# A change to a kernel

A Trainium2 kernel in Tile. Each change is traced through the code before it is run; then its result is given, and at the end why.

## The inputs

From the reference program:

~~~python
D_MODEL = 1024
BATCH = 1
SEQ = 256
DEPTH = 2
GRID_W = 64
ROPE_THETA = 10000.0
EPS = 1e-6
Q_BLOCK = 128
MLA_HEADS = 8
MLA_Q_LORA = 256
MLA_KV_LORA = 128
MLA_NOPE = 64
MLA_ROPE = 32
MLA_V = 64
MLA_QK = MLA_NOPE + MLA_ROPE
GQA_HEADS = 8
GQA_KV_HEADS = 2
GQA_HEAD_DIM = 64
POOL_WINDOWS = (2, 4, 8, 16)
POOL_GROUPS = 4
POOL_GROUP = 128
POOL_WIDTH = POOL_GROUPS * POOL_GROUP
N_BRANCH = 3
MLA_OUT = MLA_HEADS * MLA_V
GQA_OUT = GQA_HEADS * GQA_HEAD_DIM
D_FF = 2816
CONV_W = 3
IN_SIZES = (MLA_Q_LORA, MLA_KV_LORA, MLA_ROPE,
            GQA_HEADS * GQA_HEAD_DIM, GQA_KV_HEADS * GQA_HEAD_DIM, GQA_KV_HEADS * GQA_HEAD_DIM,
            POOL_WIDTH, N_BRANCH * D_MODEL)
IN_WIDTH = (MLA_Q_LORA + MLA_KV_LORA + MLA_ROPE
            + (GQA_HEADS + 2 * GQA_KV_HEADS) * GQA_HEAD_DIM
            + POOL_WIDTH + N_BRANCH * D_MODEL)
PLE_DIM = 256
HEAD_DIM = 64
DIFF_HEADS = 4
DSA_HEADS = 8
IDX_HEADS = 8
IDX_DIM = 64
TOPK_MAX = 256
N_GROUPS = 4
D_EXPERT = 256
def setup_inputs(seed=0):
    out = dict(first_inputs(seed))
    for name, value in second_inputs(seed + 1).items():
        if name != "x":
            out[name + "_2"] = value
    return out
def setup_inputs(seed=0):
    import zlib
    import numpy as np
    out = dict(_drawn_inputs(seed))
    spreads = {}
    factors = {'mla_q_norm_g': 2.944,
     'mla_q_head_g': 2.921,
     'mla_k_head_g': 2.713,
     'gqa_q_head_g': 3.018,
     'gqa_k_head_g': 2.96,
     'ffn_conv_b': 2.801,
     'diff_subln_g_2': 8.0,
     'ln1_g_2': 2.866,
     'ln1_b_2': 2.937,
     'b_route_group_2': 8.0,
     'b_route_expert_2': 8.0,
     'ln2_g_2': 3.539,
     'ln2_b_2': 3.038}
    for name, (base, spread) in spreads.items():
        noise = np.random.default_rng([zlib.crc32(name.encode()), seed]).standard_normal(out[name].shape)
        drawn = base * np.exp(spread * noise) if base else spread * noise
        out[name] = __import__('jax').numpy.asarray(drawn.astype(out[name].dtype))
    for name, factor in factors.items():
        out[name] = (out[name] * factor).astype(out[name].dtype)
    return out
~~~

## The kernel

This version passes the check below. Parts that the changes do not touch are left out, as marked.

~~~python
import math
from contextlib import ExitStack, nullcontext
import numpy as np
import concourse.bass as bass
import concourse.tile as tile
from concourse import mybir
F32 = mybir.dt.float32
F32R = mybir.dt.float32r
I32 = mybir.dt.int32
AF = mybir.ActivationFunctionType
ALU = mybir.AluOpType
AX = mybir.AxisListType
PSUM = bass.MemoryType.PSUM
P = 128
S = 256
D = 1024
DEPTH = 2
# ... lines 18 to 22 left out
CAP = 32
TOPK = 64
C_ID, C_CM, C_TRI, C_IOTA, C_THR = 0, 128, 512, 640, 672
C_CCM, C_SSM, C_CCG, C_SSG, C_INVF, C_EDGE, C_OWN = 680, 744, 808, 936, 1064, 1080, 1144
C_N = 1148
T_AN, T_FN, T_PS, T_CW, T_CB, T_QN, T_KVN, T_SUB, T_LG, T_LB = 0, 8, 16, 20, 152, 196, 198, 199, 200, 208
# ... lines 29 to 31 left out
WIDE = {"w_in": (D, 4768), "mla_w_uq": (256, 768), "mla_w_ukv": (128, 1024), "w_branch_mla": (512, D),
        "w_branch_gqa": (512, D), "w_branch_pool": (512, D), "w_out": (D, D), "ffn_w_up": (D, 2 * DFF),
        "ffn_w_down": (DFF, D), "w_in_2": (D, 5704), "w_branch_diff_2": (512, D), "w_branch_dsa_2": (512, D),
        "w_out_2": (D, D)}
BLOCKS = {n: [(0, D, 2)] for n in ("w_out", "w_out_2", "ffn_w_down")}
# ... lines 37 to 43 left out
class Merge:
# ... lines 45 to 47 left out
    def gate(self, b, cb):
        def f():
            net = self.net
            g = self.g[b, cb] = net.big([P, 4, S], name="gate")
            def done(j, ps):
                net.nc.scalar.activation(g[:, 2 * j:2 * j + 2], ps, AF.Tanh, scale=0.5)
            net.proj_feat(self.xf, self.wg, 8, self.c0 + 1024 * b + 512 * cb, done)
        return f
    def add(self, b, cb):
        def f():
# ... lines 58 to 60 left out
            first, last = b == self.order[0], b == self.order[-1]
            if first:
                self.m[cb] = net.big([P, 4, S], name="m")
            if last and self.parts is None:
                self.parts = net.new_h()
            def done(j, ps):
                g = self.g[b, cb][:, 2 * j:2 * j + 2]
                m = self.m[cb][:, 2 * j:2 * j + 2]
                if first:
                    nc.vector.scalar_tensor_tensor(m, g, 1.0, ps, op0=ALU.add, op1=ALU.mult)
                    return
                u = net.t2([P, 2, S])
                nc.vector.scalar_tensor_tensor(u, g, 1.0, ps, op0=ALU.add, op1=ALU.mult)
                nc.gpsimd.tensor_add(m, m, u)
                if last:
                    hh, ll = (p[:, 4 * cb + 2 * j:4 * cb + 2 * j + 2] for p in self.parts)
                    nc.scalar.activation(hh, m, AF.Copy, scale=0.5)
                    nc.vector.scalar_tensor_tensor(ll, m, 0.5, hh.bitcast(F32), op0=ALU.mult, op1=ALU.subtract)
            net.proj_feat(lambda k: (o[0][:, k], o[1][:, k]), w, 4, 512 * cb, done)
        return f
class Net:
    def __init__(self, ctx, tc, ins, out, ring=6, hl=4, nb4=13, dbg=None):
        self.tc, self.nc, self.i, self.out, self.dbg = tc, tc.nc, ins, out, dbg or {}
# ... lines 84 to 86 left out
        self.hl = pool("hl", hl)
        self.b4 = pool("b4", nb4)
        self.b2 = pool("b2", 10)
        self.xp = pool("xp", 1)
        self.tp = pool("tp", 2)
        self.acc = pool("acc", 4, space=PSUM)
        self.w = pool("w", 4, space=PSUM)
        self.n = 0
# ... lines 95 to 102 stand in the diff
    def big(self, shape, dt=F32, name="b"):
        return self.b4.tile(shape, dt, tag="b4", name=self.nm(name))
    def tmp(self, tag, shape, dt=F32, bufs=None):
        return self.tp.tile(shape, dt, tag=tag, name=self.nm(tag), **({"bufs": bufs} if bufs else {}))
    def small(self, shape):
        n = math.prod(shape[1:]) * 4
        assert n in (256, 512)
        return self.tmp(f"s{n}", shape, bufs={256: 7, 512: 10}[n])
    def t2(self, shape, dt=F32):
        return self.b2.tile(shape, dt, tag="b2", name=self.nm("t2"))
    def pacc(self):
        return self.acc.tile([P, 512], F32, tag="acc", name=self.nm("acc"))
    def pw(self):
        return self.w.tile([P, 512], F32, tag="w", name=self.nm("w"))
    def load_raw(self, src, shape):
        t = self.ring.tile([P, 2048], F32, tag="ring", name=self.nm("ring"))
# ... lines 119 to 121 left out
    def load(self, src):
        if self.ahead:
            want, v = self.ahead.pop(0)
            assert want == src, (want, src)
            return v
        return self.load_raw(self.block(src), src[2::2])
    def block(self, src):
        (name, l), k0, nk, c0, n = src
        rows, cols = WIDE[name]
        assert (c0, n, nk) in BLOCKS[name], (name, c0, n, nk)
        at = (l * cols + c0) * rows + k0 * P * n
        ap = self.i[name]
        return bass.AP(tensor=ap.tensor, offset=ap.offset + at, ap=[[nk * n, P], [1, nk * n]])
    def load_ahead(self, srcs):
        for src in srcs:
            self.ahead.append((src, self.load_raw(self.block(src), src[2::2])))
    def new_parts(self):
# ... lines 139 to 144 stand in the diff
        out = []
        step = -(-a // -(-a * per // 1024))
        for k in range(0, a, step):
            m = min(step, a - k)
            hv, lv = (t[:, :m * per].rearrange("p (a b) -> p a b", a=m) for t in self.new_parts())
            nc.scalar.copy(hv, v[:, k:k + m])
# ... lines 151 to 156 stand in the diff
        mm(out, a[0], b[1], start=False, stop=False)
        mm(out, a[1], b[0], start=False, stop=stop)
    def flush(self):
        todo, self.todo = self.todo, []
        for f in todo:
            f()
    def proj_tok(self, xs, w, nk, c0, n, done):
        acc = [self.pacc() for _ in range(2)]
        step = min(4, nk)
        for k0 in range(0, nk, step):
            u = self.unit((w, k0, step, c0, n))
# ... lines 168 to 173 left out
    def proj_feat(self, x, w, nk, c0, done):
        n = 2048 // nk
        for c in range(0, 512, n):
            u = self.unit((w, 0, nk, c0 + c, n))
# ... lines 178 to 182 left out
    def feat_pair(self, ps, x, u, c, cut=1):
        n = S // cut
        for t in range(cut):
            for f in range(2):
                for k in range(len(u)):
                    wt = [part[:, c + f * P:c + (f + 1) * P] for part in u[k]]
                    self.mm3(ps[:, f * S + t * n:f * S + (t + 1) * n], wt, [v[:, t * n:(t + 1) * n] for v in x(k)],
                             k == 0, k == len(u) - 1)
    def proj_full(self, xs, srcs, nu, done):
        acc = [[self.pacc() for _ in range(2)] for _ in range(2)]
# ... lines 193 to 198 left out
    def full_step(self, acc, xs, srcs, steps, nu):
        us = [self.unit(srcs(i)) for i in steps]
        for t in range(2):
            for i, u in zip(steps, us):
                for c in range(2):
                    for k in range(2):
                        wt = [part[:, c * 512:(c + 1) * 512] for part in u[k]]
                        self.mm3(acc[t][c], xs(2 * i + k, t), wt, i == 0 and k == 0, i == nu - 1 and k == 1)
    def to_parts(self, hh, ll, ps, scale=None):
        nc = self.nc
        if scale is None:
            nc.scalar.copy(hh, ps)
            nc.vector.tensor_sub(ll, ps, hh.bitcast(F32))
            return
        if not isinstance(ps, list):
            hh, ll, ps, scale = [hh], [ll], [ps], [scale]
        for h, p, s in zip(hh, ps, scale):
            nc.scalar.activation(h, p, AF.Identity, scale=s)
        for h, lo, p, s in zip(hh, ll, ps, scale):
            nc.vector.scalar_tensor_tensor(lo, p, s, h.bitcast(F32), op0=ALU.mult, op1=ALU.subtract)
    def new_h(self):
        h = self.xp.tile([P, 8, S], F32R, tag="hH", name=self.nm("hH"))
        lo = self.xp.tile([P, 8, S], F32R, tag="hL", name=self.nm("hL"))
        return h, lo
    def transpose_x(self, src, gcol=None):
        nc = self.nc
        hh, ll = self.new_h()
        for t in range(2):
            sl = slice(t * P, (t + 1) * P)
            for j in range(2):
                ps = self.pw().rearrange("p (a b) -> p a b", a=4)
                for a in range(4):
                    c = 4 * j + a
                    nc.tensor.transpose(ps[:, a], src(t)[:, c * P:(c + 1) * P], self.ident)
                if gcol is None:
                    self.to_parts(hh[:, 4 * j:4 * j + 4, sl], ll[:, 4 * j:4 * j + 4, sl], ps)
                else:
                    self.to_parts([hh[:, 4 * j + a, sl] for a in range(4)], [ll[:, 4 * j + a, sl] for a in range(4)],
                                  [ps[:, a] for a in range(4)], [gcol[:, 4 * j + a:4 * j + a + 1] for a in range(4)])
        return hh, ll
    def rms_transpose(self, gcol):
        nc = self.nc
        xn = []
        for t in range(2):
            ss = self.tmp("ss", [P, 2], bufs=2)
            rs = self.tmp("rs", [P, 1], bufs=2)
# ... lines 245 to 251 left out
            for n in range(2):
                sl = slice(n * 512, (n + 1) * 512)
# ... lines 254 to 261 left out
        self.ident = c[:, C_ID:C_ID + P]
# ... lines 263 to 275 left out
        r = self.cp.tile([P, R_N], F32, tag="rows", name=self.nm("rows"))
        self.bcast_row(r, self.i["rows"], l * R_N, R_N)
        return r
    def softmax_T(self, lq, rk, scale, mask=None):
        nc = self.nc
        ps = self.pw()
# ... lines 282 to 286 left out
        nm = self.tmp("nm", [P, 2], bufs=4)
# ... lines 288 to 293 left out
        else:
            src = self.t2([P, 512])
            for t in range(2):
                sl = slice(off[t], off[t] + nk[t])
# ... lines 298 to 300 left out
        for t in range(2):
            sl = slice(off[t], off[t] + nk[t])
# ... lines 303 to 305 left out
    def normalise(self, pr, su, causal):
# ... lines 307 to 309 left out
        for t in range(2):
            sl = (slice(0, P) if t == 0 else slice(P, P + S)) if causal else slice(t * S, t * S + S)
# ... lines 312 to 314 left out
        ps = self.pw()
# ... lines 316 to 330 left out
        nc.gpsimd.tensor_scalar(dst, src, eps, None, op0=ALU.add)
        nc.gpsimd.tensor_tensor(dst, dst, self.half[:, :dst.shape[-1]], op=ALU.pow)
    def evac(self, dst, src):
        self.nev += 1
        if self.nev % 2:
            self.nc.scalar.copy(dst, src)
        else:
            self.nc.vector.tensor_copy(dst, src)
    def pair_out(self, pts, vs, causal, hh, ll):
        nc = self.nc
        ps = self.pw()
# ... lines 342 to 353 left out
        for _, n, i in order:
            seqs[n][i]()
    def first_layer(self, l):
        nc, i = self.nc, self.i
        ft = self.ft[:, l]
        rows = self.row_params(l)
# ... lines 360 to 362 left out
        hh, ll = self.rms_transpose(ft[:, T_AN:T_AN + 8])
        xs = lambda k, t: (hh[:, k, t * P:(t + 1) * P], ll[:, k, t * P:(t + 1) * P])
        xf = lambda k: (hh[:, k], ll[:, k])
        def tables(cc, ss, n, g, gs):
            t1 = self.small([P, 2, n])
            t2 = self.small([P, 2, n])
# ... lines 369 to 380 left out
        def rope(dst, src, tab, t, nh, half, bt, add):
            t1, t2 = tab
# ... lines 383 to 388 left out
        rs = self.tmp("mrs", [P, 2, 3], bufs=1)
# ... lines 390 to 426 left out
        def gqa_q(t, ps):
# ... lines 428 to 438 left out
            def f():
                tr = self.pw()
# ... lines 441 to 444 left out
        def gqa_kv(t, ps):
# ... lines 446 to 455 left out
            def f():
                tr = self.pw()
# ... lines 458 to 467 left out
        def head_T(dst, src, t):
            def f():
                tr = self.pw()
# ... lines 471 to 518 left out
        def pool_branch():
            po.extend(self.big([P, 4, S], F32R, "po") for _ in range(2))
            pb = self.big([P, 4, 272], name="pb")
            pc = self.big([P, 3, 272], name="pc")
            add = nc.gpsimd.tensor_add
# ... lines 524 to 594 left out
    def ffn(self, l):
        nc, i = self.nc, self.i
        ft = self.ft[:, l]
        hh, ll = self.rms_transpose(ft[:, T_FN:T_FN + 8])
# ... lines 599 to 603 left out
        def up(j):
# ... lines 605 to 610 left out
            for g in range(2):
# ... lines 612 to 616 left out
                for f in range(2):
                    o, u = cv[g][:, f], ps[g][:, f * S:(f + 1) * S]
                    nc.vector.scalar_tensor_tensor(o[:, 1:], u[:, :S - 1], tap(0, f), o[:, 1:], op0=ALU.mult, op1=ALU.add)
                    nc.vector.scalar_tensor_tensor(o[:, :S - 1], u[:, 1:], tap(2, f), o[:, :S - 1], op0=ALU.mult,
                                                   op1=ALU.add)
# ... lines 622 to 625 left out
            self.mark = nc.vector.tensor_sub(a[:, 1], cv[0], a[:, 0].bitcast(F32)).ins
            parts[j] = a
        def down(*js):
            def xs(k, t):
                a = parts[k // 2]
                return a[:, 0, k % 2, t * P:(t + 1) * P], a[:, 1, k % 2, t * P:(t + 1) * P]
            self.full_step(acc, xs, lambda j: (w_dn, 2 * j, 2, 0, D), js, nb)
        for j in range(nb):
            up(j)
            if 0 < j < nb - 1:
                down(j - 1)
        down(nb - 2, nb - 1)
# ... lines 638 to 648 left out
    def rotations(self):
# ... lines 650 to 653 left out
        with self.tc.issue_after(self.mark):
            nc.vector.tensor_copy(pf, pi)
        a, k, b = (self.tmp(f"rot{n}", [P, 2, 16], bufs=1) for n in range(3))
        invf = self.c[:, None, C_INVF:C_INVF + 16].to_broadcast([P, 2, 16])
        nc.vector.tensor_mul(a, invf, pf[:, :, None].to_broadcast([P, 2, 16]))
        magic = 12582912.0
        nc.vector.tensor_scalar(k, a, 1 / (2 * math.pi), magic, op0=ALU.mult, op1=ALU.add)
        nc.vector.tensor_scalar(k, k, -magic, None, op0=ALU.add)
# ... lines 662 to 665 left out
        for cc in (c1, c2, c3):
            nc.vector.scalar_tensor_tensor(a, k, -cc, a, op0=ALU.mult, op1=ALU.add)
# ... lines 668 to 670 left out
        nc.vector.tensor_scalar(b, b, -1.0, math.pi / 2, op0=ALU.mult, op1=ALU.add)
# ... lines 672 to 676 left out
        self.gsub = self.cp.tile([P, DEPTH, 1], F32, name="gsub")
        with self.tc.issue_after(self.last_pow):
            for l in range(DEPTH):
                nc.gpsimd.tensor_scalar(self.gsub[:, l], self.ft[:, l, T_SUB:T_SUB + 1],
                                        (1.0 - self.lam_init(l)) * math.sqrt(128.0), None, op0=ALU.mult)
    def second_layer(self, l, out=None):
        nc, i = self.nc, self.i
        rows = self.row_params(l)
        c = self.c
        w_in = ("w_in_2", l)
# ... lines 687 to 693 stand in the diff
        prod = self.small([P, 2, 64])
        lam = self.tmp("lam", [P, 2], bufs=2)
        nlam = self.tmp("nlam", [P, 1], bufs=2)
        nc.gpsimd.tensor_mul(prod, lp[:, :, 0], lp[:, :, 1])
        nc.vector.reduce_sum(lam, prod, axis=AX.X)
        nc.scalar.activation(lam, lam, AF.Exp)
        nc.gpsimd.tensor_sub(nlam, lam[:, 1:2], lam[:, 0:1])
        nc.gpsimd.tensor_scalar(nlam, nlam, -lam_init, None, op0=ALU.add)
        def rope(dst, src, t, nh):
            nc.scalar.copy(dst[:, :, 16:], src[:, :, 16:])
            bc = lambda ap: ap[:, None, :].to_broadcast([P, nh, ap.shape[-1]])
            bt = self.small([P, 8, 16])[:, :nh]
# ... lines 706 to 709 left out
        iq = [self.big([P, 10, 64], name="iq") for _ in range(2)]
# ... lines 711 to 715 left out
        def idx_b(t, ps):
# ... lines 717 to 719 left out
            def f():
                tr, tk = self.pw(), self.pw()
                q = iq[t].rearrange("p h d -> p (h d)")
                for j in range(4):
                    nc.tensor.transpose(tr[:, j * P:(j + 1) * P], q[:, j * P:(j + 1) * P], self.ident)
                nc.tensor.transpose(tk[:, :P], q[:, 512:640], self.ident)
                self.evac(iqT[:, :, t * P:(t + 1) * P], v3(tr, 4))
                self.evac(ikT[:, t * P:(t + 1) * P], tk[:, :P])
            self.todo.append(f)
        mb = self.t2([P, 3 * P])
        score = self.t2([P, 3 * P])
        sls = (slice(0, P), slice(P, 3 * P))
        def idx_scores(t):
            def f():
                n = P * (t + 1)
                sc = score[:, sls[t]]
                for j in range(4):
                    b, hs = 64 * (j % 2), (2 * (j // 2), 2 * (j // 2) + 1)
                    ps = self.pw()[:, :2 * n]
                    for m, h in enumerate(hs):
                        nc.tensor.matmul(ps[:, m * n:(m + 1) * n], iqT[b:b + 64, h, t * P:(t + 1) * P],
                                         ikT[b:b + 64, :n], start=True, stop=True)
                    r = self.t2([P, 512])[:, :2 * n]
                    nc.scalar.activation(r, ps, AF.Relu)
                    for m, h in enumerate(hs):
                        nc.vector.scalar_tensor_tensor(sc, r[:, m * n:(m + 1) * n],
                                                       iw[:, t, 2 * h + j % 2:2 * h + j % 2 + 1],
                                                       cm[:, sls[t]] if j + m == 0 else sc, op0=ALU.mult, op1=ALU.add)
# ... lines 748 to 760 left out
        def heads_T(name, c0):
            dst = self.big([P, 4, S], name=name)
            def done(t, ps):
# ... lines 764 to 766 left out
                def f():
                    tr = self.pw()
# ... lines 769 to 787 left out
        def alloc(parts, name):
            return lambda: parts.extend(self.big([P, 4, S], F32R, name) for _ in range(2))
        def diff_head(h):
            def f():
# ... lines 792 to 800 left out
                for t in range(2):
                    nc.vector.scalar_tensor_tensor(pr[0][:, sls[t]], pr[1][:, sls[t]], r[:, t:t + 1], pr[0][:, sls[t]],
                                                   op0=ALU.mult, op1=ALU.add)
                pt = self.probs_T(pr[0], True)
                ps = self.pw()
# ... lines 806 to 810 left out
                rs = self.tmp("drs", [P, 2], bufs=2)
                o = self.t2([P, S])
# ... lines 813 to 815 left out
                nc.vector.scalar_tensor_tensor(rs, su[0], 128 * LN_EPS, su[0], op0=ALU.mult, op1=ALU.mult)
                nc.vector.tensor_add(ss, ss, rs)
                nc.gpsimd.tensor_tensor(rs, ss, self.half[:, :2], op=ALU.pow)
                for t in range(2):
                    nc.vector.tensor_scalar(o[:, t * P:(t + 1) * P], ps[:, t * P:(t + 1) * P], rs[:, t:t + 1], None,
                                            op0=ALU.mult)
                tr = self.pw()
                for t in range(2):
                    nc.tensor.transpose(tr[:, t * P:(t + 1) * P], o[:, t * P:(t + 1) * P], self.ident)
                self.to_parts(ya[0][:, h], ya[1][:, h], tr[:, :S], self.gsub[:, l])
# ... lines 826 to 840 left out
        self.weave([alloc(yb, "yb")] + [dsa_head(h) for h in range(8)],
                   [mg.gate(0, 1), mg.add(0, 0), mg.add(0, 1), mg.gate(1, 0), mg.gate(1, 1)])
        mg.add(1, 0)()
        mg.add(1, 1)()
        w_out = ("w_out_2", l)
        self.load_ahead([(w_out, k, 2, 0, D) for k in range(0, 8, 2)])
        self.early, self.slot = [], 0
        self.early = [self.weights(src) for src in [self.gate_embed(l)[:, 2 * n * D:2 * (n + 1) * D] for n in range(2)]
                      + [self.expert("gate", l, 0)]]
# ... lines 850 to 857 stand in the diff
            self.nc.gpsimd.memset(r, 0.0)
# ... lines 859 to 892 stand in the diff
        ft = self.ft[:, l]
        gain = lambda k: (ft[:, T_LG + k:T_LG + k + 1], ft[:, T_LB + k:T_LB + k + 1])
        wr = self.t2([P, 8, 64])
        nc.sync.dma_start(wr, i["wr"][l].rearrange("(p c) f -> p c f", p=P))
        z = [self.big([P, 8, P], name="z") for _ in range(2)]
        xr = [self.big([P, 4, S], name="xr") for _ in range(2)]
        lg, pick, m8, wk = (self.small([P, 2, 64])[:, :, :40] for _ in range(4))
# ... lines 900 to 906 left out
        pr4 = self.small([P, 2, 4, 8])
        nmx = self.tmp("rnm", [P, 2, 2], bufs=1)
        mask, place, cnt, comb = (self.small([P, 2, 32]) for _ in range(4))
        oneh = [self.big([P, 32, CAP], name="oneh") for _ in range(2)]
        for t in range(2):
            mu, rs = self.moments(t)
            xv = self.x[:, t].rearrange("q (p c) -> q c p", c=8)
            for n in range(2):
                nc.vector.tensor_scalar(z[t][:, 4 * n:4 * n + 4], xv[:, 4 * n:4 * n + 4], mu, rs, op0=ALU.subtract,
                                        op1=ALU.mult)
        turned, logits = [None, None], []
        for t in range(2):
            sl = slice(t * P, (t + 1) * P)
            for j in range(2):
                ps = self.pw()
                for a in range(4):
                    turned[t] = nc.tensor.transpose(ps[:, a * P:(a + 1) * P], z[t][:, 4 * j + a], self.ident).ins
                for a in range(4):
                    self.affine(j, xr[j][:, a, sl], ps[:, a * P:(a + 1) * P], *gain(4 * j + a))
        for t in range(2):
            sl = slice(t * P, (t + 1) * P)
            ps = self.pw()
            for k in range(8):
                nc.tensor.matmul(ps[:, :64], xr[k // 4][:, k % 4, sl], wr[:, k], start=k == 0, stop=k == 7)
            logits.append(ps)
        masked = None
        for t in range(2):
            with self.tc.issue_after(masked) if t else nullcontext():
                nc.vector.tensor_add(lg[:, t, :36], logits[t][:, :36], rows[:, R_BR:R_BR + 36])
# ... lines 936 to 944 left out
            masked = nc.vector.scalar_tensor_tensor(v3(mask[:, t], 4), v3(wk[:, t, :32], 4), -2e38,
                                                    oh[:, t, :, None].to_broadcast([P, 4, 8]), op0=ALU.is_lt,
                                                    op1=ALU.mult).ins
        for t in range(2):
            masked = nc.vector.tensor_scalar(place[:, t], mask[:, t], -1e4, 1e4, op0=ALU.mult, op1=ALU.add).ins
        for t in range(2):
            ps = self.pw()
            nc.tensor.matmul(ps[:, :32], c[:, C_TRI:C_TRI + P], mask[:, t], start=True, stop=True)
            self.counted = nc.tensor.matmul(ps[:, 32:64], self.ones, mask[:, t], start=True, stop=True).ins
            if t:
                nc.vector.tensor_add(place[:, 1], place[:, 1], cnt[:, 0])
            with self.tc.issue_after(masked):
                nc.vector.tensor_add(place[:, t], place[:, t], ps[:, :32])
            nc.vector.tensor_copy(cnt[:, t], ps[:, 32:64])
            placed = self.one_hot(oneh[t], place[:, t], 0, 4)
        with self.tc.issue_after(placed):
            for t in range(2):
                placed = self.one_hot(oneh[t], place[:, t], 4, 32)
        ohb = oh[:, :, :, None].to_broadcast([P, 2, 4, 8])
        nc.vector.tensor_mul(pr4, le, ohb)
        nc.vector.reduce_sum(el, pr4.rearrange("p t g e -> p t e g"), axis=AX.X)
        nc.vector.reduce_sum(sel, mask.rearrange("p t (g e) -> p t e g", g=4), axis=AX.X)
        nc.vector.reduce_max(nmx[:, 1], el, axis=AX.X)
# ... lines 968 to 973 left out
        nc.vector.reduce_sum(den, w2, axis=AX.X)
        nc.vector.tensor_mul(den, den, sm)
        nc.vector.reciprocal(den, den)
        nc.gpsimd.tensor_mul(w2, w2, den[:, :, None].to_broadcast([P, 2, 8]))
        for t in range(2):
            nc.gpsimd.tensor_mul(v3(comb[:, t], 4), oh[:, t, :, None].to_broadcast([P, 4, 8]),
                                 w2[:, t, None, :].to_broadcast([P, 4, 8]))
        nc.gpsimd.tensor_add(cnt[:, 0], cnt[:, 0], cnt[:, 1])
        mx = self.tmp("emx", [P, 1], bufs=1)
        nc.vector.reduce_max(mx, cnt[:, 0], axis=AX.X)
        over = self.tmp("over", [P, 7], bufs=1)
        nc.vector.tensor_scalar(over, c[:, C_THR:C_THR + 7], mx, None, op0=ALU.is_lt)
        nc.vector.reduce_sum(mx, over, axis=AX.X)
        more = self.tmp("more", [P, 1], I32, bufs=1)
        nc.vector.tensor_copy(more, mx)
        def keep(after):
            for h in range(2):
                with self.tc.issue_after(after):
                    g1, b1 = (self.spread(l, 0, r, h) for r in range(2))
                for t in range(2):
                    x = self.x[:, t, h * 512:(h + 1) * 512]
                    zv = z[t].rearrange("q c p -> q p c")[:, 64 * h:64 * h + 64]
# ... lines 996 to 1002 stand in the diff
                nc.vector.tensor_scalar(place, place, -float(CAP), None, op0=ALU.add)
                again = [self.big([P, 32, CAP], name="oneh") for _ in range(2)]
# ... lines 1005 to 1010 stand in the diff
        else:
            self.last_affine = self.nc.vector.tensor_scalar(dst, src, scale, offset, op0=ALU.mult, op1=ALU.add).ins
    def one_hot(self, out, place, a=0, b=32):
        n = b - a
        return self.nc.vector.tensor_tensor(out[:, a:b], self.c[:, None, C_IOTA:C_IOTA + CAP].to_broadcast([P, n, CAP]),
                                            place[:, a:b, None].to_broadcast([P, n, CAP]), op=ALU.is_equal).ins
    def weights(self, src, bare=False):
        if self.early:
            return self.early.pop(0)
        n = self.slot if self.slot < 3 else (self.slot - 3) % (self.n_ring + self.n_hl + 2) + 3
        self.slot += 1
        if n < 2:
            parts = [self.big([P, D], name="we") for _ in range(2)]
        elif n == 2:
            parts = [self.t2([P, 512]) for _ in range(4)]
        elif n < 3 + self.n_ring:
            parts = [self.ring.tile([P, 2 * D], F32, tag="ring", name=self.nm("we"))]
        elif n < 3 + self.n_ring + self.n_hl:
            parts = [self.hl.tile([P, 2 * D], F32, tag="HL", name=self.nm("we"))]
        else:
            parts = [self.xp.tile([P, 2 * D], F32, tag=("hH", "hL")[n - 3 - self.n_ring - self.n_hl], name=self.nm("we"))]
        if bare:
# ... lines 1033 to 1039 stand in the diff
            self.nc.sync.dma_start(t, src[:, j * n:(j + 1) * n])
            out += [t[:, q:q + 512] for q in range(0, n, 512)]
        return out
    def expert(self, w, l, e):
        return self.i[f"w_exp_{w}_2"][l, e // 8, e % 8].rearrange("(p c) f -> p (c f)", p=P)
    def gate_embed(self, l):
        return self.i["w_ple_gate_2"][l].rearrange("(p c) f -> p (c f)", p=P)
    def expert_pass(self, l, z, oneh, comb, gain, weights, main=None):
        nc = self.nc
        mm = nc.tensor.matmul
        flat = lambda ap: ap.rearrange("p a b -> p (a b)")
        pair_tiles = lambda: [self.big([P, 4, S], name="xg") for _ in range(2)]
        keep, embed = main or (None, None)
        def gather(xg, pair, lo, n):
            per = 512 // n
            for j in range(8 // per):
                ps = self.pw()
                ks = range(per * j, per * j + per)
                for a, k in enumerate(ks):
                    for t in range(2):
                        mm(ps[:, a * n:(a + 1) * n], z[t][:, k], flat(oneh[t])[:, pair * S + lo:pair * S + lo + n],
                           start=t == 0, stop=t == 1)
                for a, k in enumerate(ks):
                    self.affine(j, xg[k // 4][:, k % 4, lo:lo + n], ps[:, a * n:(a + 1) * n], *gain(k))
        xg = pair_tiles()
        gather(xg, 0, 0, P)
        if main:
# ... lines 1067 to 1072 stand in the diff
            for m, w in enumerate(("gate", "up")):
                if final and m:
                    last = embed.send(last)
                wt = [weights(self.expert(w, l, 4 * g + e)) for e in range(4)]
                for k in range(8):
                    for e in range(4):
                        with self.tc.issue_after(last) if final and m and k + e == 0 else nullcontext():
                            last = mm(ps[32 * e:32 * e + 32, m * S:(m + 1) * S],
                                      xg[k // 4][:, k % 4, h0 + 32 * e:h0 + 32 * e + 32],
                                      wt[e][k // 2][:, k % 2 * S:(k % 2 + 1) * S], start=k == 0, stop=k == 7,
                                      tile_position=(0, 32 * e)).ins
            if final:
                with self.tc.issue_after(last):
                    self.gb = [self.spread(l, 1, r // 2, r % 2, self.pacc()) for r in range(4)]
            if g == 0:
                gather(xg, 0, P, P)
            elif g % 2 and g < 7:
                xg = pair_tiles()
                gather(xg, g // 2 + 1, 0, S)
            sil = self.t2([P, S])
            hid = self.t2([P, 2, P])
            nc.scalar.activation(sil, ps[:, :S], AF.Silu)
            nc.vector.tensor_mul(hid, sil.rearrange("s (p c) -> s c p", c=2),
                                 ps[:, S:].rearrange("s (p c) -> s c p", c=2))
            if main and g == 0:
                keep(last)
# ... lines 1099 to 1115 stand in the diff
                    for e, (v, _) in enumerate(wd):
                        src = self.expert("down", l, 4 * g + e).rearrange("p (c f) -> p c f", c=2)
                        nc.sync.dma_start(v.rearrange("p (c f) -> p c f", c=2)[:, :, n * 512:(n + 1) * 512],
                                          src[:, :, n * 512:(n + 1) * 512])
                wd = [q for _, q in wd]
            y = self.big([P, D], name="y")
            def down(n):
                pd = self.pw()
                sl = slice(n * 512, (n + 1) * 512)
                for j in range(2):
                    for e in range(4):
                        mm(pd[32 * e:32 * e + 32], hs[:, j * P + 32 * e:j * P + 32 * e + 32], wd[e][2 * j + n],
                           start=j == 0, stop=j == 1, tile_position=(0, 32 * e))
                if n == 0:
                    nc.scalar.activation(y[:, sl], pd, AF.Identity, scale=sw)
                else:
                    nc.vector.tensor_scalar(y[:, sl], pd, sw, None, op0=ALU.mult)
# ... lines 1133 to 1139 stand in the diff
                for t in range(2):
                    scatter(t, 0)
                down(1)
                for t in range(2):
                    scatter(t, 1)
            else:
                down(1)
                for t in range(2):
                    for n in range(2):
                        scatter(t, n)
            if main and g < 4:
                embed.send(last)
            elif main and g == 6:
                next(embed)
    def embed(self, l, xr, turned):
        nc, i = self.nc, self.i
        src = self.gate_embed(l)
        acc = {(t, h): self.pacc() for t in range(2) for h in range(2)}
        def step(t, n, lhs, w, a, last, hs=(0, 1)):
            for h in hs:
                m = nc.tensor.matmul(acc[t, h], lhs[:, t * P:(t + 1) * P], w[2 * a + h], start=n == 0, stop=n == last)
            return m.ins
        w = [self.weights(src[:, 2 * n * D:2 * (n + 1) * D]) for n in range(2)]
        x0 = lambda t, k, hs=(0, 1): step(t, k, xr[0][:, k], w[k // 2], k % 2, 7, hs)
        with self.tc.issue_after(turned):
            x0(0, 0)
            x0(0, 1, (0,))
        with self.tc.issue_after(self.counted):
            x0(0, 1, (1,))
        after = yield
        for t, ks in ((0, (2, 3)), (1, range(4))):
            with self.tc.issue_after(after):
# ... lines 1172 to 1174 left out
        sl = lambda h: slice(h * 512, (h + 1) * 512)
        pT = self.t2([P, 2, S])
        nc.sync.dma_start(pT, i["pT"][l].rearrange("(p c) t -> p c t", p=P))
        w = self.weights(i["w_ple_2"][l].rearrange("(p c) f -> p (c f)", p=P))
        pe = [self.big([P, D], name="pe") for _ in range(2)]
        for t in range(2):
            for h in range(2):
                ps = self.pw()
                for k in range(2):
                    nc.tensor.matmul(ps, pT[:, k, t * P:(t + 1) * P], w[2 * k + h], start=k == 0, stop=k == 1)
                self.evac(pe[t][:, sl(h)], ps)
        yield
        for n in range(2, 4):
            w = self.weights(src[:, 2 * n * D:2 * (n + 1) * D])
            after = (yield) if n == 3 else None
            with self.tc.issue_after(after) if n == 3 else nullcontext():
                for k in range(2 * n, 2 * n + 2):
                    for t in range(2):
                        last = step(t, k, xr[1][:, k % 4], w, k % 2, 7)
            if n == 2:
                yield
        for h in range(2):
            for t in range(2):
                v, x = self.t2([P, 512]), self.x[:, t, sl(h)]
                nc.scalar.activation(v, acc[t, h], AF.Tanh, scale=0.5)
                nc.vector.scalar_tensor_tensor(v, v, 1.0, pe[t][:, sl(h)], op0=ALU.add, op1=ALU.mult)
                nc.vector.scalar_tensor_tensor(x, v, 0.5, x, op0=ALU.mult, op1=ALU.add)
        yield last
# ... lines 1203 to 1232 left out
def _blocks(name, w):
    rows, cols = WIDE[name]
# ... lines 1235 to 1262 left out
def program(tc, ins, out, dbg=None):
# ... lines 1264 to 1272 left out
def kernel(**inputs):
# ... lines 1274 to 1277 left out
    ins = {n: nc.dram_tensor(f"in_{n}", a.shape, mybir.dt.from_np(a.dtype), kind="ExternalInput").ap()
# ... lines 1279 to 1284 left out
~~~

## The check

Each version is built for the chip and then run in the instruction-level simulator with its race detector on. The run must end, and the outputs must be finite and agree with the reference within bounds. A version can fail by a data race, a semaphore race, a deadlock, NaN or inf, wrong values, a read of memory that it has not written, or a refusal by the build. The simulator fills memory that was never written with NaN and refuses most reads of bytes that still belong to an earlier tile. Tile gives a tile its slot at its first write; tiles of one tag take their slots in the order in which the code first writes them, while other ready work may be reordered; a deadlock over slots is found when the kernel is built.

## Change 1, to the kernel above

~~~diff
--- before.py
+++ after.py
@@ -95,8 +95,9 @@
         self.nev = 0
         self.pts = {}
         self.n_ring, self.n_hl = ring, hl
-        self.ahead = []
+        self.ahead, self.cut = [], []
         self.todo = []
+        self.turned = None
     def nm(self, s):
         self.n += 1
         return f"{s}_{self.n}"
@@ -139,6 +140,10 @@
         t = self.hl.tile([P, 2, 1024], F32R, tag="HL", name=self.nm("HL"))
         return t[:, 0], t[:, 1]
     def unit(self, src):
+        if self.cut:
+            want, u = self.cut.pop(0)
+            assert want == src, (want, src)
+            return u
         nc = self.nc
         v = self.load(src)
         a, per = src[2], src[4]
@@ -151,6 +156,8 @@
             nc.vector.tensor_sub(lv, v[:, k:k + m], hv.bitcast(F32))
             out += [(hv[:, j], lv[:, j]) for j in range(m)]
         return out
+    def cut_ahead(self, n):
+        self.cut = [(src, self.unit(src)) for src in [src for src, _ in self.ahead[:n]]]
     def mm3(self, out, a, b, start, stop):
         mm = self.nc.tensor.matmul
         mm(out, a[0], b[0], start=start, stop=False)
@@ -687,7 +694,8 @@
         lam_init = self.lam_init(l)
         cm = c[:, C_CM:C_CM + 3 * P]
         v3 = lambda ap, a: ap.rearrange("p (a b) -> p a b", a=a)
-        hh, ll = self.transpose_x(lambda t: self.x[:, t])
+        hh, ll = self.turned or self.transpose_x(lambda t: self.x[:, t])
+        self.turned = None
         xs = lambda k, t: (hh[:, k, t * P:(t + 1) * P], ll[:, k, t * P:(t + 1) * P])
         xf = lambda k: (hh[:, k], ll[:, k])
         lp = rows[:, R_LAM:R_LAM + 256].rearrange("p (a b d) -> p a b d", a=2, b=2)
@@ -850,8 +858,7 @@
         self.residual(*mg.parts, w_out, ALPHA)
         self.dump("sr", l, self.x)
         nxt = [(("w_in_2", l + 1), k0, 4, c0, n) for c0, n in ((3072, 320), (3392, 264), (0, 512)) for k0 in (0, 4)][:5]
-        self.experts(l, rows, lambda: self.load_ahead(nxt) if l + 1 < DEPTH else None)
-        self.layer_norm(l, out)
+        self.experts(l, rows, nxt if l + 1 < DEPTH else [], out)
     def norm_rows(self):
         r = self.ln_rows = self.cp.tile([P, 512], F32, name="ln_rows")
         with self.tc.issue_after(self.last_pow):
@@ -859,34 +866,57 @@
         for j, n in enumerate(("ln1_g", "ln1_b", "ln2_g", "ln2_b")):
             n_rows = 2 * DEPTH
             self.nc.sync.dma_start(r[j * n_rows:(j + 1) * n_rows], self.i[f"{n}_2"].rearrange("l (a n) -> (l a) n", a=2))
+    def norm_row(self, l, norm, which, h):
+        r = (2 * norm + which) * 2 * DEPTH + 2 * l + h
+        return self.ident[:, r:r + 1].to_broadcast([P, P])
     def spread(self, l, norm, which, h, ps=None):
         ps = self.pw() if ps is None else ps
-        r = (2 * norm + which) * 2 * DEPTH + 2 * l + h
-        self.nc.tensor.matmul(ps, self.ident[:, r:r + 1].to_broadcast([P, P]), self.ln_rows, start=True, stop=True)
+        self.nc.tensor.matmul(ps, self.norm_row(l, norm, which, h), self.ln_rows, start=True, stop=True)
         return ps
-    def moments(self, t):
+    def moments(self, t, keep=None):
         nc = self.nc
-        st = self.tmp("st", [P, 2, 6], bufs=2)
-        mv = self.tmp("mv", [P, 2], bufs=2)
-        rs = self.tmp("lrs", [P, 1], bufs=2)
+        st, mv, rs = keep or self.moment_tiles()
         for n in range(2):
             nc.vector.bn_stats(st[:, n], self.x[:, t, n * 512:(n + 1) * 512])
         nc.vector.bn_aggr(mv, st.rearrange("p a b -> p (a b)"))
         self.rsqrt(rs, mv[:, 1:2], LN_EPS)
         return mv[:, 0:1], rs
-    def layer_norm(self, l, out=None):
+    def moment_tiles(self):
+        return [self.tmp(n, s, bufs=2) for n, s in (("st", [P, 2, 6]), ("mv", [P, 2]), ("lrs", [P, 1]))]
+    def layer_norm(self, l, stats, out):
         nc = self.nc
-        gb = self.gb
-        for t in range(2):
-            mu, rs = self.moments(t)
+        mu, rs = zip(*((mv[:, 0:1], rs) for _, mv, rs in stats))
+        halves = [(t, h, self.x[:, t, h * 512:(h + 1) * 512]) for t in range(2) for h in range(2)]
+        def centre(t, h, x):
+            nc.vector.scalar_tensor_tensor(x, x, mu[t], self.gb[h], op0=ALU.subtract, op1=ALU.mult)
+        def scale(t, h, x):
+            return nc.vector.scalar_tensor_tensor(x, x, rs[t], self.gb[2 + h], op0=ALU.mult, op1=ALU.add).ins
+        if out is not None:
+            for t, h, x in halves:
+                centre(t, h, x)
+                scale(t, h, x)
+                nc.sync.dma_start(out[0, t * P:(t + 1) * P, h * 512:(h + 1) * 512], x)
+            return
+        diag = [self.small([P, P]) for _ in range(2)]
+        for t in range(2):
+            nc.vector.tensor_scalar(diag[t], self.ident, rs[t], None, op0=ALU.mult)
             for h in range(2):
-                sl = slice(h * 512, (h + 1) * 512)
-                x = self.x[:, t, sl]
-                nc.vector.scalar_tensor_tensor(x, x, mu, gb[h], op0=ALU.subtract, op1=ALU.mult)
-                nc.vector.scalar_tensor_tensor(x, x, rs, gb[2 + h], op0=ALU.mult, op1=ALU.add)
-                if out is not None:
-                    nc.sync.dma_start(out[0, t * P:(t + 1) * P, sl], x)
-    def experts(self, l, rows, ahead):
+                centre(*halves[2 * t + h])
+        hh, ll = self.new_h()
+        for t in range(2):
+            sl = slice(t * P, (t + 1) * P)
+            for j in range(2):
+                ps = self.pw().rearrange("p (a b) -> p a b", a=4)
+                for a in range(4):
+                    nc.tensor.matmul(ps[:, a], self.ln_rows[:, a * P:(a + 1) * P],
+                                     self.norm_row(l, 1, 1, j), start=True, stop=False)
+                    nc.tensor.matmul(ps[:, a], self.x[:, t, (4 * j + a) * P:(4 * j + a + 1) * P], diag[t], start=False,
+                                     stop=True)
+                self.to_parts(hh[:, 4 * j:4 * j + 4, sl], ll[:, 4 * j:4 * j + 4, sl], ps)
+        self.turned = hh, ll
+        for t, h, x in halves:
+            scale(t, h, x)
+    def experts(self, l, rows, ahead, out):
         nc, i = self.nc, self.i
         c = self.c
         v3 = lambda ap, a: ap.rearrange("p (a b) -> p a b", a=a)
@@ -996,7 +1026,11 @@
                     nc.vector.scalar_tensor_tensor(v3(x, 64), zv, ALPHA, v3(g1, 64), op0=ALU.mult, op1=ALU.mult)
                     nc.vector.scalar_tensor_tensor(x, b1, ALPHA, x, op0=ALU.mult, op1=ALU.add)
         self.expert_pass(l, z, oneh, comb, gain, self.weights, (keep, self.embed(l, xr, turned[0])))
-        ahead()
+        self.load_ahead(ahead)
+        stats = [self.moment_tiles() for _ in range(2)]
+        for t in range(2):
+            self.moments(t, stats[t])
+        self.cut_ahead(len(ahead[:2]))
         n = nc.values_load(more[0:1, 0:1], min_val=0, max_val=7)
         with self.tc.If(n > 0):
             with self.tc.For_i(0, n, 1):
@@ -1005,6 +1039,9 @@
                 for t in range(2):
                     self.one_hot(again[t], place[:, t])
                 self.expert_pass(l, z, again, comb, gain, self.spare)
+            for t in range(2):
+                self.moments(t, stats[t])
+        self.layer_norm(l, stats, out)
     def affine(self, j, dst, src, scale, offset):
         if j % 2 == 0:
             self.nc.scalar.activation(dst, src, AF.Identity, scale=scale, bias=offset)
@@ -1033,7 +1070,9 @@
             return parts[0], [parts[0][:, q:q + 512] for q in range(0, 2 * D, 512)]
         return self.quarters(parts, src)
     def spare(self, src, bare=False):
-        return self.quarters([self.hl.tile([P, 2 * D], F32, tag="HL", name=self.nm("we"))], src)
+        self.slot += 1
+        tag = ("hH", "hL")[self.slot % 2]
+        return self.quarters([self.xp.tile([P, 2 * D], F32, tag=tag, name=self.nm("we"))], src)
     def quarters(self, parts, src):
         out, n = [], 2 * D // len(parts)
         for j, t in enumerate(parts):
@@ -1067,6 +1106,18 @@
             next(embed)
         for g in range(8):
             final = main and g == 7
+            tr = self.pw()
+            for t in range(2):
+                nc.tensor.transpose(tr[:, t * P:(t + 1) * P], flat(oneh[t])[:, g * P:(g + 1) * P], self.ident)
+            for t in range(2):
+                mm(tr[:, S:S + 4], flat(oneh[t])[:, g * P:(g + 1) * P], comb[:, t, 4 * g:4 * g + 4], start=t == 0,
+                   stop=t == 1)
+            at = self.t2([P, S])
+            own = self.tmp("own", [P, 4], bufs=2)
+            sw = self.tmp("sw", [P, 1], bufs=2)
+            nc.vector.tensor_copy(at, tr[:, :S])
+            nc.vector.tensor_mul(own, tr[:, S:S + 4], self.c[:, C_OWN:C_OWN + 4])
+            nc.vector.reduce_sum(sw, own, axis=AX.X)
             ps = self.pw()
             h0 = (g % 2) * P
             last = None
@@ -1099,17 +1150,8 @@
             tr = self.pw()
             for j in range(2):
                 nc.tensor.transpose(tr[:, j * P:(j + 1) * P], hid[:, j], self.ident)
-            for t in range(2):
-                nc.tensor.transpose(tr[:, S + t * P:S + (t + 1) * P], flat(oneh[t])[:, g * P:(g + 1) * P], self.ident)
-            hs = self.t2([P, 512])
-            self.evac(hs, tr)
-            ps = self.pw()
-            for t in range(2):
-                mm(ps[:, :4], flat(oneh[t])[:, g * P:(g + 1) * P], comb[:, t, 4 * g:4 * g + 4], start=t == 0, stop=t == 1)
-            own = self.tmp("own", [P, 4], bufs=2)
-            sw = self.tmp("sw", [P, 1], bufs=2)
-            nc.vector.tensor_mul(own, ps[:, :4], self.c[:, C_OWN:C_OWN + 4])
-            nc.vector.reduce_sum(sw, own, axis=AX.X)
+            hs = self.t2([P, S])
+            self.evac(hs, tr[:, :S])
             wd = [weights(self.expert("down", l, 4 * g + e), final) for e in range(4)]
             if final:
                 for n in range(2):
@@ -1133,7 +1175,7 @@
             def scatter(t, n):
                 sl = slice(n * 512, (n + 1) * 512)
                 pb = self.pw()
-                mm(pb, hs[:, S + t * P:S + (t + 1) * P], y[:, sl], start=True, stop=True)
+                mm(pb, at[:, t * P:(t + 1) * P], y[:, sl], start=True, stop=True)
                 nc.vector.tensor_add(self.x[:, t, sl], self.x[:, t, sl], pb)
             down(0)
             if final:
~~~

### Trace

1. Hunks in order.
- `__init__`: adds `self.cut` and `self.turned`.
- `unit`: pops from `self.cut` first. `cut_ahead(n)` splits preloaded ring units into HL tiles.
- `second_layer` start: uses `self.turned` in place of `transpose_x`.
- Call of `experts`: passes `nxt` or `[]`, and `out`.
- `norm_row`, `moments(keep)`, `moment_tiles`: tags st, mv, lrs, two buffers each.
- `layer_norm`: a diagonal matmul writes transposed parts to hH/hL through `w` banks.
- `experts` end: preload, moments, cut, then the `If`, with moments again inside it.
- `spare`: HL (4 slots) becomes hH/hL in alternation (pool `xp`, 1 buffer per tag).
- `expert_pass`: the token transpose and `sw` move to the top of each g, with a new `at` (b2). `hs` shrinks to [P, S], and `scatter` reads `at`.

2. `cut_ahead`: does `unit` pop from the list being built? The list is complete before `self.cut` is assigned, so `if self.cut:` is false during the calls. The sources are copied by `self.ahead[:n]` before `load` pops them. For the last layer `ahead` is `[]` and n is 0. This closes.

3. HL count of the cut. Each unit has a = 4 and per = 320, so 1280 columns. `-(-1280 // 1024)` is 2 and step is 2, giving two HL tiles per unit. Two units take four tiles, which equals `hl=4`. They are last read in the next layer, so all HL slots stay held across the `If`. That explains why `spare` leaves HL.

4. New `layer_norm` values. The bias matmul has lhsT `ln_rows[:, a*P:...]` and as rhs the broadcast identity column r, giving beta[f] in every token column. The second has lhsT the centred x slice and rhs `diag[t]`, giving x[tok, f]·rs[tok] at [f, tok]. The sum is the normalised output transposed. r uses half j, and x uses chunk 4j+a; these agree. `centre` runs before the matmul and `scale` is written after it, so the order of reads and writes of x is tracked. K is 128 on both sides, and the dtypes are float32. Values close provided that each group's two matmuls are not separated by another group's start in that bank. The Trainium skill (PSUM) states that a first matmul clears the bits of the whole bank in its quadrants. So this block needs TensorE writes into one PSUM tile to keep code order.

5. Operands. `centre` and `scale` have one PSUM input (`gb`) and one in SBUF, so VectorE's limit of one PSUM tensor input is met. `own` reads `tr` in PSUM and C_OWN in SBUF. `tr[:, S:S+4]` lies beside finished transposes in one bank; its start clears bits but not data. `gb` holds the four `acc` banks through the `If`, and a pass with `main=None` asks for none. These close.

6. Stats. `moments(t, stats[t])` writes before the `If`, and again inside it after the loop has changed x. If the branch is not taken the first values stand, and x is then unchanged. b2: early expert weights (4), at, sil, hid, hs and pT come to 9 of 10. No fault.

7. `spare` now. Inside the loop the call is `self.expert_pass(l, z, again, comb, gain, self.spare)`. For each g and m, `wt = [weights(self.expert(w, l, 4 * g + e)) for e in range(4)]` makes four tiles. Each is [P, 2048] in one DMA, as `len(parts)` is 1. Tags alternate, say hL, hH, hL, hH. `xp` is `pool("xp", 1)`, so there is one slot per tag and two in all. wt[2] takes wt[0]'s slot and wt[3] takes wt[1]'s. Can four tiles pass through two slots?

8. The readers run `for k in range(8): for e in range(4):`.
- k = 0: e = 0 reads wt[0], e = 1 reads wt[1], e = 2 reads wt[2].
- wt[2]'s DMA needs wt[0] released, and wt[0]'s last reader is k = 7, e = 0, the 29th matmul.
- In code order the third matmul waits on a DMA that waits on the 29th, which follows the third. That is a cycle.
The old `spare` had four HL slots, exactly enough for four tiles.

9. Could the scheduler run k = 0..7 of e = 0 and e = 1 first? All 32 matmuls write one tile `ps` in one bank, with partitions 32e to 32e+31. By address, e = 0 and e = 2 are disjoint. Tile, however, tracks dependencies by bank: two TensorE instructions on one bank get queue order, so the pair keeps its traced order without a semaphore. Two places rely on the same order. `issue_after(last) if final and m and k + e == 0` ties only the first matmul of a block, which is useful only if the others follow it. Step 4's beta matmuls need no `diag`; were they free to move ahead, their starts would clear open groups in the bank. The reading that frees the weights would thus endanger step 4's sums.

10. The down projection repeats the demand. `wd` is four tiles, and wd[0] is read by `down(0)` and `down(1)`, while wd[2] is needed inside `down(0)`. A middle group such as g = 4 and the last, g = 7 (`final` is None here), behave the same.

11. Does the runtime count rescue it? `n` may be 0, but the `If` body is scheduled whatever `n` is, and slot deadlocks are found at build. Does the main pass have the problem? `weights` cycles through 6 ring, 4 HL and hH/hL, twelve slots, so four tiles fit. Only the spare pass is hit.

12. Remaining places. The next layer's `new_h` follows the `If`, when hH/hL are free of spare tiles. The first two `unit` calls of the next layer meet the sources asserted in `want == src`, in the order that `nxt` was already consumed. The HL tiles free up as those projections run. Nothing there.

13. Ranking. The certain shortage is two slots for four simultaneously read tiles in `spare`. It becomes a cycle if same-bank TensorE writes keep code order, which the bank tracking supports. Freedom to reorder would let the pass build, but would make wrong values possible in step 4. The forecast is a slot deadlock found when the kernel is built, in the spare pass at the first gate block.

Verdict before the run: it deadlocks (chance of passing: 17 in 100).

### Result

The version deadlocked.

~~~text
DeadlockException: Deadlock detected!
Tile we_1923_12602 (needed by I-12603, InstDMACopy from kernel.py::1079) is waiting for a slot of tag 'hH' of pool 'xp' (bufs=1); all of that tag's slots are held by we_1921_12598.
Tile we_1924_12604 (needed by I-12605, InstDMACopy from kernel.py::1079) is waiting for a slot of tag 'hL' of pool 'xp' (bufs=1); all of that tag's slots are held by we_1922_12600.
If the tiles on a line above must be live at the same time, raise bufs= for their tag or give some of them another tag.
  line 1323, in kernel: with tile.TileContext(nc) as tc:
~~~

## Trying a fix

Steps 7 and 8 found it: `we_1923` waits for `hH` held by `we_1921`, and `we_1924` for `hL` held by `we_1922`, each tag with bufs=1. This repair supplies four slots; the ring has idle ones once the cut has read two of five preloads.

~~~diff
--- before.py
+++ after.py
@@ -1072,6 +1072,6 @@
     def spare(self, src, bare=False):
         self.slot += 1
-        tag = ("hH", "hL")[self.slot % 2]
-        return self.quarters([self.xp.tile([P, 2 * D], F32, tag=tag, name=self.nm("we"))], src)
+        pool, tag = ((self.xp, "hH"), (self.xp, "hL"), (self.ring, "ring"), (self.ring, "ring"))[self.slot % 4]
+        return self.quarters([pool.tile([P, 2 * D], F32, tag=tag, name=self.nm("we"))], src)
     def quarters(self, parts, src):
         out, n = [], 2 * D // len(parts)
~~~

Four consecutive spare tiles now take `hH`, `hL` and two ring slots. With the default of six ring slots, three uncut preloads leave three free, so each block of four fits and the next block only waits for earlier readers. All HL tiles keep the cut. The remaining risk is a smaller ring set in a left-out line, or a fault in the stats rewritten inside the `If` or in the new `layer_norm`, which the deadlock hid. Chance of passing: 82 in 100.

The patched version deadlocked.

~~~text
DeadlockException: Deadlock detected!
Tile HL_2185_13987 (needed by I-13988, InstTensorCopy from kernel.py::155) is waiting for a slot of tag 'HL' of pool 'hl' (bufs=4); all of that tag's slots are held by HL_1906_12514, HL_1907_12517, HL_1908_12520, HL_1909_12523.
Tile we_1921_12598 (needed by I-12540, BassTileConditionalBlock from kernel.py::1035) is waiting for a slot of tag 'ring' of pool 'ring' (bufs=6); only 3 of that tag's slots are held (by ring_1897_12492, ring_1898_12494, ring_1899_12496), but this control-flow block can't start until as many are free as its body uses.
If the tiles on a line above must be live at the same time, raise bufs= for their tag or give some of them another tag.
  line 1323, in kernel: with tile.TileContext(nc) as tc:
~~~

### A second try, on top of the first

The first fault is likely gone: no `hH` or `hL` wait remains. The first patch fell short because its count of three free ring slots was not what the block must have. The conditional block I-12540 waits for ring slots for `we_1921`; of bufs=6 three are held by `ring_1897`, `ring_1898` and `ring_1899`, the three of five preloads that `cut_ahead(len(ahead[:2]))` leaves uncut. Their readers stand in the next layer, after the block, and the body likely runs ahead into more than three slots. The `HL_2185` wait is likely a consequence: the four cut tiles are read after the block too. A repair must leave the whole ring free at the `If`. Preloading only the two units that are cut, and the other three after it, does so; HL would cost the cut.

~~~diff
--- before.py
+++ after.py
@@ -1027,5 +1027,5 @@
                     nc.vector.scalar_tensor_tensor(x, b1, ALPHA, x, op0=ALU.mult, op1=ALU.add)
         self.expert_pass(l, z, oneh, comb, gain, self.weights, (keep, self.embed(l, xr, turned[0])))
-        self.load_ahead(ahead)
+        self.load_ahead(ahead[:2])
         stats = [self.moment_tiles() for _ in range(2)]
         for t in range(2):
@@ -1042,4 +1042,5 @@
             for t in range(2):
                 self.moments(t, stats[t])
+        self.load_ahead(ahead[2:])
         self.layer_norm(l, stats, out)
     def affine(self, j, dst, src, scale, offset):
~~~

At the `If` both preloaded units have been read by the cut, so all six ring slots and both `xp` slots are free, while the body asks nothing of HL. The three remaining loads follow the block and keep the order that `want == src` asserts. Remaining risks are `diag` in the small slots, the stats rewritten inside the `If`, and values of the new `layer_norm`, none of which has run yet. Chance of passing: 83 in 100.

The patched version passed the check.

The run confirms that neither deadlock remains and that the outputs agree; the patched version was not run on a chip. The patch cures the fault and keeps the cut, but three of the five preloads, which stood before the `If` in the kernel and in the change, now stand after it. "A repair must leave the whole ring free" is unproven: the message asks only for "as many" slots "as its body uses" and gives no number. That the body runs ahead was a supposition.

## Why change 1 failed

The deciding rule: a tile waits while all slots of its tag are held, as the message says, and a slot is freed only after the last access to its tile. Before the change four HL slots served the four tiles of a block, and no cut tile held HL across the `If`.

The second fault has another rule, again the message's: a control-flow block starts only when each tag has as many slots free as its body uses, apart from those that the body's tiles already hold. A tile written before the block and read after it, and not used in it, counts against that number, so the count of tiles live at once in the body does not decide: each four spare tiles take two from the ring, and three free ring slots were still too few. The first patch made this second fault. The ring was safe before that patch because `spare` did not use it; its preloads could then stay across the block.

On a chip. The build stops while the instructions are being ordered, so no program exists and nothing reaches a chip.

The trace in hindsight. The forecast was right. Steps 7 and 8 decided it, and both hold: four tiles, two slots, and a release that comes with the 29th matmul, 7 × 4 + 1.

The result fits step 9's reading for this block: the matmuls were not regrouped by expert. Step 7's order of tags was only supposed; the messages show hH first. Step 3 rests on the default `hl=4`, and the main pass's twelve slots in step 11, 6 + 4 + 2, also on `ring=6`; the second message bears out both. Step 3's held HL tiles appear there too. Step 10's shortage in the down projection was never reached alone; the patched version gives those calls four slots as well. The order that step 4 needs inside a bank stands unchanged in the patched version, which met the check.

To carry over. When a change moves a helper's tiles to another tag or pool, count how many of them the caller's innermost loop reads before it finishes with the first, and compare that, tag by tag, with the slots of the new tags. Inside a control-flow block, take off the slots held by tiles that are read after it and not used in it, and count what the whole body may use.
